# A change to a kernel

A Trainium2 kernel in raw Bass for eight cores. Each change is traced through the code before it is run; then its result is given, and at the end why.

## The inputs

From the reference program:

~~~python
D_MODEL = 1024
BATCH = 8
SEQ = 8192
DEPTH = 1
DEC_BATCH = 16
DEC_SEQ = 32
PAST_LEN = 2048
CHUNK = 64
SGU_CHUNK = 128
N_SGU_HEADS = 4
SGU_WIDTH = D_MODEL // 2
SGU_HEAD_DIM = SGU_WIDTH // N_SGU_HEADS
N_CONV_GROUPS = 4
CONV_WIDTH = D_MODEL // 2
CONV_K = 3
MIX_WIDTH = SGU_WIDTH + CONV_WIDTH
IN_PROJ = 2 * SGU_WIDTH + 3 * CONV_WIDTH
N_MEM = 256
N_MEM_HEADS = 4
MEM_HEAD_DIM = D_MODEL // N_MEM_HEADS
D_FF = -(-8 * D_MODEL // (3 * 256)) * 256
ALPHA = (2.0 * DEPTH) ** 0.25
BETA = (8.0 * DEPTH) ** -0.25
LN_EPS = 1e-5
kernel_name = 'hybrid_sgu_shortconv_memxattn_step'
def setup_inputs(seed: int = 0) -> dict:
    key = jax.random.key(seed)
    ks = iter(jax.random.split(key, 40))
    nrm = lambda shape, scale: jax.random.normal(next(ks), shape, jnp.float32) * scale
    gain = lambda shape: 1.0 + nrm(shape, 0.01)
    L = DEPTH
    return {
        'x_prompt': nrm((BATCH, SEQ, D_MODEL), 1.0),
        'x_sample': nrm((DEC_BATCH, DEC_SEQ, D_MODEL), 1.0),
        'cache_mem_k': nrm((L, DEC_BATCH, N_MEM, N_MEM_HEADS, MEM_HEAD_DIM), 1.0),
        'cache_mem_v': nrm((L, DEC_BATCH, N_MEM, N_MEM_HEADS, MEM_HEAD_DIM), BETA),
        'state_conv': nrm((L, DEC_BATCH, CONV_K - 1, CONV_WIDTH), 1.0),
        'mem_prompt': nrm((BATCH, N_MEM, D_MODEL), 1.0),
        'w_in': nrm((L, D_MODEL, IN_PROJ), D_MODEL ** -0.5),
        'sgu_ln_g': gain((L, N_SGU_HEADS, SGU_HEAD_DIM)),
        'sgu_ln_b': nrm((L, N_SGU_HEADS, SGU_HEAD_DIM), 0.01),
        'w_s': nrm((L, N_SGU_HEADS, SGU_CHUNK, SGU_CHUNK), SGU_CHUNK ** -0.5),
        'b_s': gain((L, N_SGU_HEADS, SGU_CHUNK)),
        'w_conv': nrm((L, CONV_K, CONV_WIDTH), CONV_K ** -0.5),
        'w_out': nrm((L, MIX_WIDTH, D_MODEL), BETA * MIX_WIDTH ** -0.5),
        'ln_mix_g': gain((L, D_MODEL)),
        'ln_mix_b': nrm((L, D_MODEL), 0.01),
        'w_q': nrm((L, D_MODEL, D_MODEL), D_MODEL ** -0.5),
        'w_mem_k': nrm((L, D_MODEL, D_MODEL), D_MODEL ** -0.5),
        'w_mem_v': nrm((L, D_MODEL, D_MODEL), BETA * D_MODEL ** -0.5),
        'w_mem_o': nrm((L, D_MODEL, D_MODEL), BETA * D_MODEL ** -0.5),
        'ln_mem_g': gain((L, D_MODEL)),
        'ln_mem_b': nrm((L, D_MODEL), 0.01),
        'w_gate': nrm((L, D_MODEL, D_FF), D_MODEL ** -0.5),
        'w_up': nrm((L, D_MODEL, D_FF), D_MODEL ** -0.5),
        'w_down': nrm((L, D_FF, D_MODEL), BETA * D_FF ** -0.5),
        'ln_ffn_g': gain((L, D_MODEL)),
        'ln_ffn_b': nrm((L, D_MODEL), 0.01),
    }
~~~

## The kernel

This version passes the check below. Parts that the changes do not touch are left out, as marked.

~~~python
import contextlib
import numpy as np
import concourse.bass as bass
import concourse.mybir as mybir
from concourse.bass_utils import run_bass_kernel_spmd
F32 = mybir.dt.float32
BF16 = mybir.dt.bfloat16
FP16 = mybir.dt.float16
AF = mybir.ActivationFunctionType
ALU = mybir.AluOpType
AX = mybir.AxisListType
D = 1024
DFF = 2816
ALPHA = 2.0 ** 0.25
EPS = 1e-5
NCORES = 8
SEVEN = (1, 2, 6, 7, 5, 3, 4)
PLACE = {i: k for k, i in enumerate(SEVEN)}
FSLOT = {5: 0, 6: 1, 7: 2, 3: 3, 4: 3}
PIECES = ["v0", "v1", "x0", "b0", "x1", "b1", "x2", "b2", "x3", "b3", "o00", "o01", "o10", "o11",
          "a00", "a01", "a10", "a11", "g00", "g01", "g10", "g11"]
MEMORY = ["mk00", "mk01", "mk10", "mk11", "mv00", "mv01", "mv10", "mv11", "q00", "q01", "q10", "q11"]
RM = 5
RF = 7
class Journal:
    def __init__(self):
        self.now = None
        self.source = {}
        self.awaits = {}
    def enter(self, engine, stg):
        self.now = (engine, stg)
    def signalled(self, event):
        if self.now is not None:
            self.source[event] = self.now
            self.awaits.setdefault(self.now, set())
    def awaited(self, event):
        if self.now is not None:
            self.awaits.setdefault(self.now, set()).add(event)
class Sig:
    def __init__(self, sem, known, step, name, journal):
        self.sem = sem
        self.known = known
        self.count = {}
        self.n = 0
        self.step = step
        self.name = name
        self.journal = journal
    def up(self, *key):
        assert key not in self.count, key
        self.n += self.step
        self.count[key] = self.n
        self.journal.signalled((self.name, key))
        return self.sem, self.step
    def at(self, *key):
        self.journal.awaited((self.name, key))
        return self.sem, (1 if self.known is None else self.known[key])
class Banks:
    def __init__(self, tiles, known, emptied):
        self.tiles = tiles
        self.order = []
        self.known = known
        self.emptied = emptied
    def take(self, *key):
        self.order.append(key)
        return self.tiles[(len(self.order) - 1) % len(self.tiles)]
    def before(self, *key):
        i = len(self.order) - 1 - len(self.tiles)
        if i < 0:
            return None
        k = self.order[i]
        return self.emptied[k[1]].at(*k)
    def of(self, *key):
        if self.known is None:
            return self.tiles[0]
        return self.tiles[self.known[key] % len(self.tiles)]
def products():
    out = []
    for a in range(0, 10, 2):
        b = a + 1
        out += [(a, 1), (b, 1), (a, 2), (b, 2), (a, 6), (b, 6), (a, 7), (a, 5), (b, 7), (b, 5), (a, 3), (a, 4), (b, 3), (b, 4)]
    return out + [(10, i) for i in SEVEN]
GUSEQ = products()
GPOS = {x: q for q, x in enumerate(GUSEQ)}
COST = {"xt": 0.44, "v": 1.73, "xin": 1.73, "C": 1.73, "u": 1.73, "B": 1.73, "sg": 0.22, "o": 1.73, "x1t": 0.44, "sc": 1.73, "pt": 0.22,
        "g": 1.73, "x2t": 0.44, "gu": 0.87, "ga": 1.73, "up": 1.73, "pg": 1.0, "mt": 0.44, "kv": 1.73, "kt": 0.44, "q": 0.9, "wq": 0.44,
        "qt": 0.3, "fa": 0.45, "fg": 0.45, "kts": 0.44, "pv": 0.9, "ot": 0.3, "const": 6.0}
SMALL = {"xin": 0.25, "C": 0.25, "u": 0.25, "B": 0.25, "sg": 0.05, "sc": 0.9, "xt": 0.25, "x1t": 0.25, "x2t": 0.25}
def cost(stg):
    if stg is None:
        return 0.0
    if stg[0] == "dn":
        return 1.73 if stg[3] < 2 else 1.3
    if stg[0] == "pd":
        return 1.73 if stg[2] < 2 else 1.3
    if len(stg) > 1 and stg[1] == "S" and stg[0] in SMALL:
        return SMALL[stg[0]]
    return COST.get(stg[0], 0.0)
def weave(first, second):
    def spent(x):
        return x[1] if x[0] is None else cost(x[0])
# ... lines 101 to 115 left out
def lag(t):
    return (None, t)
DELAY = {"vn": 3.2, "cv": 2.8, "st": 1.3, "lm": 2.0, "la": 2.6, "lb": 4.6, "x16": 6.2, "sn": 3.2, "qs0": 1.3, "qm0": 2.1, "qs3": 2.2,
         "qm3": 3.0, "qs1": 1.1, "qm1": 1.9, "qs2": 1.3, "qm2": 2.1, "hs": 3.0, "la3": 0.6, "lb3": 2.6, "ys": 6.0, "s2": 1.8, "s4": 2.5, "T": 1.5}
LATE = {"vector": {"C": 0.9}, "scalar": {"C": 1.9, "sc": 0.8}}
LAGS = {"x1t": (0.0, 1.3, 1.8, 2.5), "x2t": (1.0, 1.0), "ln3": (2, 4, 6, 8, 10)}
def norm_steps(u, li, s, copied=True):
    return [((k, u, li, s, 1) if k == "st" else (k, u, li, s), DELAY[k]) for k in ("st", "lm", "la", "lb") + (("x16",) if copied else ())]
def stages_in(u):
    out = []
    for s in range(4):
        out += [(("v", u, s), 0.0), (("vn", u, s), DELAY["vn"])]
    return out
def stages_mix(u):
    out = []
    for m in range(4):
        out += [(("xin", u, m), 0.0), (("C", u, m), 0.0), (("cv", u, m), DELAY["cv"]), (("sg", u, m), 0.0), (("u", u, m), 0.0), (("B", u, m), 0.0)]
    return out
def stages_out(u):
    out = []
    for s in range(4):
        out += [(("o", u, 0, s), 0.0), (("st", u, "ln1", s, 0), DELAY["st"])]
    for s in range(4):
        out.append((("o", u, 1, s), 0.0))
        out += norm_steps(u, "ln1", s)
    for s in range(4):
        out += [lag(LAGS["x1t"][s]), (("x1t", u, s), 0.0)]
    return out
def stages_att(u):
    out = []
    late = []
    for n in range(2):
        for s in range(4):
            out += [(("sc", u, n, s), 0.0), (("sn", u, n, s), DELAY["sn"])]
            late.append((n, s))
            if len(late) > 2:
                out.append((("pt", u) + late[-3], 0.0))
    return out
def stages_val(u, v):
# ... lines 155 to 164 left out
        vals += norm_steps(u, "ln2", s)
    rows2 = []
    for s in range(2):
        rows2 += [lag(LAGS["x2t"][s]), (("x2t", u, s), 0.0)]
    return out + (weave(vals, rows) if v is not None else vals) + rows2
def stages_turn(t, v):
    out = []
    for s in (2, 3):
        if v is not None:
            out += [(("v", v, s), 0.0), (("vn", v, s), DELAY["vn"])]
        out.append((("x2t", t, s), 0.0))
    return out + [(("T", t), DELAY["T"])]
def stages_gu(t, more):
    out = []
    third = [("ln3", t - 1, s) for s in range(4)]
    if t == 1:
        third.append(("ln3", "S", 0))
    n = 0
    for k, (c, i) in enumerate(GUSEQ):
        p = c // 2
        last = c % 2 == 1 or c == 10
        out.append((("gu", t, c, i), 0.0))
        if last and i in (2, 5, 3, 4):
            q = {2: 0, 5: 3, 3: 1, 4: 2}[i]
            out += [(("qs", t, p, q), DELAY["qs%d" % q]), (("qm", t, p, q), DELAY["qm%d" % q])]
            if i == 4:
                out.append((("hs", t, p), DELAY["hs"]))
        if n < len(third) and k == LAGS["ln3"][n]:
            v, s = third[n][1:]
            n += 1
            out += [(("lm", v, "ln3", s), 0.0), (("la", v, "ln3", s), DELAY["la3"]), (("lb", v, "ln3", s), DELAY["lb3"]), (("ys", v, s), DELAY["ys"])]
        if 30 <= k < 34 and more:
            out.append((("xr", t + 1, k - 30), 0.0))
    return out
def stages_dn(t):
    out = []
    for i in SEVEN:
        for g in range(3):
            out.append((("dn", t, i, g), 0.0))
        if i == 1:
            out += [(("s2", t, k), DELAY["s2"] + 0.7 * k) for k in range(3)]
        elif i == 2:
            out += [(("s4", t, k), DELAY["s4"] + 0.7 * k) for k in range(3)]
    return out
LANES = {
    "tensor": {"F": ("gu", "dn", "ga", "up", "pg", "pd")},
    "vector": {"F": ("gu", "qm", "hs", "s2", "s4", "T", "up", "pg", "fm", "fd", "dn", "pd"), "N": ("st", "lm", "la", "lb"), "S": ("sc", "sn"),
               "V": ("v", "vn")},
    "scalar": {"E": ("x1t", "x2t"), "C": ("xin", "C"), "V": ("vn",), "X": ("x16",), "S": ("sc",), "P": ("pt",), "G": ("gu",),
               "Q": ("qs", "ga", "pg")},
    "gpsimd": {"V": ("v",), "L": ("lm",), "H": ("hs",)},
    "sync": {"F": ("gu", "dn", "fd", "fm"), "Y": ("ys", "xr")},
}
SPENT = {
    "vector": {"v": 1.45, "vn": 0.2, "C": 0.65, "cv": 1.3, "sg": 0.62, "u": 0.62, "B": 0.62, "o": 0.62, "g": 0.62, "st": 0.62, "lm": 0.5, "la": 1.25,
               "lb": 1.25, "sc": 0.62, "sn": 0.8, "gu": 0.62, "qm": 0.6, "hs": 0.37, "s2": 0.65, "s4": 0.65, "T": 2.6, "up": 0.62, "pg": 0.25,
               "fm": 3.0, "fd": 1.7, "kv": 0.62, "pd": 0.62, "const": 8.0},
    "scalar": {"xt": 1.03, "x1t": 1.03, "x2t": 1.03, "x16": 1.05, "vn": 1.5, "xin": 0.6, "C": 0.7, "sc": 1.35, "pt": 0.6, "gu": 0.6, "qs": 0.6,
               "ga": 0.6, "pg": 0.28, "fm": 3.1, "kv": 0.6, "kt": 1.03, "fa": 0.6, "fg": 0.6, "wq": 1.03, "mt": 1.03, "q": 0.6, "qt": 0.6,
               "kts": 1.03, "pv": 0.6, "ot": 0.6},
    "gpsimd": {"v": 1.2, "C": 0.3, "cv": 0.3, "lm": 1.6, "hs": 1.0, "B": 4.0},
    "sync": {},
}
URGENT = {("vector", "la"): 3.0, ("vector", "lb"): 3.0, ("vector", "st"): 7.0, ("vector", "lm"): 1.5, ("vector", "vn"): -2.9, ("vector", "dn"): 9.5,
          ("vector", "s4"): -1.9, ("vector", "sn"): -2.1, ("scalar", "C"): 4.6, ("scalar", "xin"): -1.0, ("scalar", "vn"): -5.0,
          ("scalar", "x1t"): -1.4}
WINDOW = {"tensor": 0.05, "vector": 0.1, "scalar": 0.2, "gpsimd": 0.1, "sync": 0.1}
AHEAD = 26.0
def spent(engine, stg):
    if engine == "tensor":
        return cost(stg)
    if engine == "vector" and stg[0] == "dn":
        return {1: 1.25, 2: 2.5, 6: 1.25, 5: 3.7, 3: 2.5, 4: 2.5}.get(stg[2], 0.0) if stg[3] == 2 else 0.05
    if engine == "vector" and stg[0] == "gu":
        return 0.62 if stg[3] in (2, 5, 4) else 0.02
    return SPENT[engine].get(stg[0], 0.1)
def landing(name):
    return 14.0 if name[:4] == "d_xt" else 4.0 if name[:2] == "d_" else 0.0
def plan(journal, when):
    lanes = {}
    for engine, stg in journal.awaits:
        name = "M"
        for lane, kinds in LANES[engine].items():
            if stg[0] in kinds:
                name = lane
        if name == "N" and stg[2] == "ln3":
            name = "N3"
        lanes.setdefault(engine, {}).setdefault(name, []).append(stg)
    for engine, by in lanes.items():
        for lane in by.values():
            lane.sort(key=lambda stg: when[engine][stg])
    makers = {}
    for item, events in journal.awaits.items():
        makers[item] = [(journal.source[e], landing(e[0])) for e in events if e in journal.source and journal.source[e][1] != item[1] or item[1] != ("const",) and e in journal.source and journal.source[e] != item]
    done = {}
    free = {e: 0.0 for e in lanes}
    at = {e: {lane: 0 for lane in by} for e, by in lanes.items()}
    orders = {e: [] for e in lanes}
    left = sum(len(lane) for by in lanes.values() for lane in by.values())
    ready = {}
    def ready_at(item):
        if item not in ready:
            t = 0.0
            for m, dma in makers[item]:
                if m not in done:
                    return None
                t = max(t, done[m] + (dma or (0.32 if m[0] == "tensor" else 0.15)))
            ready[item] = t
        return ready[item]
    def pick(e):
        heads = []
        for lane, i in at[e].items():
            if i < len(lanes[e][lane]):
                stg = lanes[e][lane][i]
                t = ready_at((e, stg))
                key = when[e][stg] + URGENT.get((e, stg[0]), 0.0)
                heads.append((None if t is None else max(t, free[e]), key, lane, stg))
        able = [h for h in heads if h[0] is not None]
        if not able:
            return None
        if e == "tensor":
            low = min(h[1] for h in heads)
            able = [h for h in able if h[1] <= low + AHEAD] or []
            if not able:
                return None
        first = min(h[0] for h in able)
        return min((h for h in able if h[0] <= first + WINDOW[e]), key=lambda h: h[1])
    best = {e: None for e in lanes}
    stale = set(lanes)
    while left:
        for e in stale:
            best[e] = pick(e)
        live = [e for e in best if best[e] is not None]
        assert live, {e: [(lane, lanes[e][lane][i]) for lane, i in at[e].items() if i < len(lanes[e][lane])] for e in lanes}
        e = min(live, key=lambda x: best[x][0])
        t, _, lane, stg = best[e]
        at[e][lane] += 1
        free[e] = t + spent(e, stg)
        done[(e, stg)] = free[e]
        orders[e].append(stg)
        left -= 1
        stale = set(lanes)
    return orders
def build(NT):
    _, _, journal, when = program(NT, None, None)
    orders = plan(journal, when)
    _, known, _, _ = program(NT, None, orders)
    return program(NT, known, orders)[0]
def program(NT, known, orders):
    journal = Journal()
    nc = bass.Bass("TRN2", target_bir_lowering=False)
    SEQ = NT * 512
    S = "S"
    def din(name, shape, dt=F32):
        return nc.dram_tensor(name, shape, dt, kind="ExternalInput").ap()
    def dout(name, shape, dt=F32):
        return nc.dram_tensor(name, shape, dt, kind="ExternalOutput").ap()
    xp = din("x_prompt", [SEQ, D])
    xs = din("x_sample", [64, D])
    xpt = din("x_prompt_t", [NT, 2, 128, 2048])
    xst = din("x_sample_t", [128, 512])
    ckt = din("cache_k_t", [2, 128, 2048])
    cvt = din("cache_v_p", [2, 128, 2048])
    memt = din("mem_prompt_t", [128, 2048])
    small = din("small_t", [128, 32])
    sgu_g = din("sgu_ln_g", [1, 512])
    sgu_b = din("sgu_ln_b", [1, 512])
    w_st = din("w_s_t", [128, 512])
    w_sst = din("w_s_sample_t", [64, 256])
    b_s = din("b_s", [1, 512])
    b_ss = din("b_s_sample", [1, 256])
    w_open = din("w_open", [len(PIECES[:14] + MEMORY), 128, 2048])
    w_mo = din("w_mem_o", [2, 128, 4096])
    w_gu = din("w_gate_up", [11, 128, 4096])
    w_down = din("w_down", [11, 128, 2048])
    ln_g = [din("ln_mix_g", [1, D]), din("ln_mem_g", [1, D]), din("ln_ffn_g", [1, D])]
    ln_b = [din("ln_mix_b", [1, D]), din("ln_mem_b", [1, D]), din("ln_ffn_b", [1, D])]
    yp = dout("y_prompt", [SEQ, D])
    ys = dout("y_sample", [64, D])
    mk_o = dout("mem_k_prompt_t", [128, 2048])
    mv_o = dout("mem_v_prompt_t", [128, 2048])
    cvp_o = dout("conv_prompt", [2, 512])
    cvs_o = dout("conv_sample", [4, 512])
    sv_o = dout("sgu_v_sample", [64, 512])
    wscM = nc.dram_tensor("wscM", [len(PIECES), 128, 2048], BF16, kind="Internal").ap()
    wscG = nc.dram_tensor("wscG", [39, 128, 2048], FP16, kind="Internal").ap()
    wscD = nc.dram_tensor("wscD", [21, 128, 2048], FP16, kind="Internal").ap()
    MI = {n: i for i, n in enumerate(PIECES)}
    with contextlib.ExitStack() as st:
        def T(name, shape, dt):
            return st.enter_context(nc.sbuf_tensor(name, shape, dt))
        mring = T("mring", [128, RM, 2048], BF16)
# ... lines 357 to 392 left out
        banks = [st.enter_context(nc.psum_tensor("bank%d" % i, [128, 512], F32)) for i in range(8)]
# ... lines 394 to 406 left out
        KT = x2flat[:, 0:2048].rearrange("p (k t) -> p k t", k=8)
        VT = x2flat[:, 2048:4096].rearrange("p (k t) -> p k t", k=8)
# ... lines 409 to 428 left out
        def mslot(n):
            return mring[:, n % RM, :]
        def fslot(n):
            return fring[:, (n % RF) * 2048:(n % RF + 1) * 2048]
        def gslot(c):
            return fring[:, ((c + 2) % 3) * 4096:((c + 2) % 3 + 1) * 4096].rearrange("p (q k a n) -> p q k a n", q=4, k=4, a=2)
        def quarter(c, i):
            j = {1: 0, 2: 2, 4: 3}[i]
            return fring[:, ((c + 2) % 3) * 4096 + j * 1024:((c + 2) % 3) * 4096 + (j + 1) * 1024]
        def summed(c, i, n):
            o = (c % 2) * 4096 + FSLOT[i] * 1024
            return form[:, o:o + n]
        DORDER = (6, 2, 3, 4, 5, 0, 1)
        def dslot(c):
            return fslot(DORDER[c % 7])
        sigs = {}
        def sig(name, step=1):
            sigs[name] = Sig(st.enter_context(nc.semaphore(name)), None if known is None else known[name], step, name, journal)
            return sigs[name]
# ... lines 448 to 476 left out
        BM = Banks(banks[4:8], None if known is None else known["BM"],
                   {"xt": s_xT, "v": s_vb, "xin": s_xin, "C": s_cx, "sg": s_tb, "u": s_mix, "B": s_mix, "o": s_res, "x1t": s_xT,
                    "sc": s_exp, "pt": s_PT, "g": s_res, "x2t": s_x2T, "cst": s_dc, "mt": s_copy, "kv": s_dc, "kt": s_copy,
                    "wq": s_copy, "fa": s_copy, "fg": s_copy, "tail": s_copy})
        BF = Banks(banks[0:4], None if known is None else known["BF"],
                   {"cst": s_dc, "xt": s_xT, "v": s_vb, "xin": s_xin, "C": s_cx, "sg": s_tb, "u": s_mix, "B": s_mix, "o": s_res,
                    "x1t": s_xT, "q": s_copy, "qt": s_copy, "kts": s_copy, "sc": s_exp, "pt": s_PT, "pv": s_copy, "ot": s_copy,
                    "g": s_res, "x2t": s_x2T, "ga": s_silu, "up": s_hq, "pg": s_hq, "pd": s_res})
        LAST = NT - 1
        OPEN = PIECES[:14] + MEMORY + PIECES[14:]
        NOPEN = len(OPEN)
        def mi(u, name):
            return OPEN.index(name) if u == 0 else NOPEN + (u - 1) * len(PIECES) + PIECES.index(name)
        MLIST = [(0, n) for n in OPEN] + [(u, n) for u in range(1, NT) for n in PIECES]
# ... lines 491 to 506 left out
        def mnext(u, name):
            n = mi(u, name) + RM
            return n if n < len(MLIST) else None
        ENDS = {"v": lambda k: ["v0", "v1"] if k[2] == 3 else [], "C": lambda k: ["x%d" % k[2]], "B": lambda k: ["b%d" % k[2]],
# ... lines 511 to 515 left out
        def ended(k):
            kind, u = k[0], k[1]
            if u == S:
                return ENDS0[kind](k) if kind in ENDS0 else []
            if u == 0:
                if kind == "kv" and k[4] == 1:
                    return ["m%s%d%d" % ("kv"[k[2]], k[3], h) for h in range(2)]
                if kind == "wq" and k[4] == 1:
                    return ["q%d%d" % (k[2], k[3])]
                if kind in ENDS0:
                    return []
            return ENDS[kind](k) if kind in ENDS else []
        def piece(t, k):
            return (t - 1) * 60 + k
        def formed(e):
            for j in (5, 6, 7, 3):
                e.wait_ge(*d_form[j][0].at("g", 10))
                e.wait_ge(*d_form[j][1].at("g", 9))
        def formed_down(e):
            for j in (5, 6, 7, 4):
                e.wait_ge(*d_sumd[j][1].at(9))
                e.wait_ge(*d_sumd[j][0].at(10))
        def kept(e):
            for c in (8, 9, 10):
                e.wait_ge(*d_pg[c % 3].at("g", c, 4))
        def fsource(k):
            if k < 39:
                return wscG[k] if k < 38 else wscG[k][:, 0:1024]
            i, g = divmod(k - 39, 3)
            return wscD[i * 3 + g] if g < 2 else wscD[i * 3 + g][:, 0:1536]
        def fdone(t, k):
            if k < 39:
                return fps.at(t, "gu", *GUSEQ[min(2 * k + 1, 76)])
            i, g = divmod(k - 39, 3)
            return fps.at(t, "dn", SEVEN[i], g)
        GROUPS = ((0, 1, 2, 3), (4, 5, 6, 7), (8, 9, 10))
        ORDER = [(("const",), 0.0)]
# ... lines 553 to 565 left out
        for w in range(2):
            for n in range(2):
                ORDER += [(("kv", 0, w, n, mc), 0.0) for mc in range(2)]
            if w == 0:
                ORDER += [(("x16", 0, "ln1", 0), 0.0), (("x16", 0, "ln1", 1), 1.0)]
                for s in range(4):
                    ORDER.append((("x1t", 0, s), 0.0))
                    ORDER.append((("x16", 0, "ln1", s + 2) if s < 2 else ("x16", S, "ln1", 0), 0.5) if s < 3 else (("x1t", S, 0), 0.0))
        for dh in range(2):
            for rh in range(2):
# ... lines 576 to 583 left out
        for n in range(2):
# ... lines 585 to 590 left out
            if n == 0:
                ORDER += [(("pv", S, i), 0.0) for i in range(2)] + [(("ot", S), 0.0), (("g", S, 0, 0), 0.0), (("st", S, "ln2", 0, 0), 1.3)]
                ORDER += [(("g", S, 1, 0), 0.0)] + norm_steps(S, "ln2", 0, False) + [(("x16", S, "ln2", 0), 6.2)]
        ORDER += [(("x2t", S, 0), 0.0), (("x16", 0, "ln2", 0), 0.5), (("x16", 0, "ln2", 1), 1.5)]
        for s in range(4):
            ORDER += [(("x2t", 0, s), 0.0)] + ([(("x16", 0, "ln2", s + 2), 0.5)] if s < 2 else [])
        first = []
        for c in range(11):
            for F in range(2):
                first += [(("ga", 0, c, F), 0.0), (("up", 0, c, F), 0.0)]
            first += [(("pg", S, c), 0.0), (("fm", c), 1.0)]
        ORDER += weave(first, stages_in(1) + stages_mix(1) + stages_out(1) if NT > 1 else [])
        first = []
        for g in range(3):
            for n in range(2):
                for v in (0, S):
                    for s in range(4 if v == 0 else 1):
                        first += [(("pd", v, g, n, s), 0.0)] + ([(("st", v, "ln3", s, n), 1.3)] if g == 2 else [])
            first += [(("fd", c), 0.0) for c in GROUPS[g]]
        ORDER += weave(first, stages_att(1) + stages_val(1, 2 if NT > 2 else None) if NT > 1 else [])
# ... lines 611 to 622 left out
        ORDER.append((("tail", LAST), 0.0))
        when = {}
        POS = {}
        behind = 0.0
        for stg, delay in ORDER:
            behind += cost(stg)
            POS[stg] = behind
            when[stg] = behind + delay
        def before(stg, later, gap=0.02):
            if later in when:
                when[stg] = min(when[stg], when[later] - gap)
        COPIED = [stg for stg, _ in ORDER if stg[0] in ("x1t", "x2t")]
        for i, stg in enumerate(COPIED[2:]):
            w = ("x16", stg[1], "ln1" if stg[0] == "x1t" else "ln2", stg[2])
            when[w] = max(when[w], when[COPIED[i]] + 0.3)
        for stg, _ in reversed(ORDER):
            k = stg[0]
            if k == "x16":
                before(stg, ("x1t" if stg[2] == "ln1" else "x2t", stg[1], stg[3]))
            elif k == "lb":
                before(stg, ("ys", stg[1], stg[3]) if stg[2] == "ln3" else ("x16",) + stg[1:])
# ... lines 644 to 647 left out
        for stg, _ in ORDER:
# ... lines 649 to 654 left out
            elif stg[0] == "T":
                before(stg, ("gu", stg[1], 0, 6))
        TAKERS = [stg for stg, _ in ORDER if stg[0] in ("xt", "v", "xin", "C", "sg", "u", "B", "o", "x1t", "sc", "pt", "g", "x2t") and stg[1] != S]
        for i, stg in enumerate(TAKERS[:-4]):
            if stg[0] == "v":
                before(("vn",) + stg[1:], TAKERS[i + 4], 0.3)
        LINE = [(when[stg], stg) for stg, _ in ORDER]
        def due(engine):
            late = LATE.get(engine, {})
            return {stg: t + i * 1e-6 + (0.0 if len(stg) > 1 and stg[1] in (0, S) else late.get(stg[0], 0.0)) for i, (t, stg) in enumerate(LINE)}
        DUE = {e: due(e) for e in ("tensor", "vector", "scalar", "gpsimd", "sync")}
        for i, (stg, _) in enumerate(ORDER):
            DUE["tensor"][stg] = POS[stg] + i * 1e-6
        def walk(engine):
            if orders is not None:
                line = orders[engine]
            elif engine == "tensor":
                line = [stg for stg, _ in ORDER]
            else:
                line = sorted(DUE[engine], key=DUE[engine].get)
            for stg in line:
                journal.enter(engine, stg)
                yield stg
            journal.now = None
        def size(u):
            return (64, 1, 64) if u == S else (128, 4, 512)
        def full(u):
            return fps if u == S else mps
        def bankset(u):
            return BF if u == S else BM
        def rowsT(u):
            return xT_s if u == S else xT
        def mixed(u):
            return mixT_s if u == S else mixT
        def res(u, s):
            return xres_s if u == S else xres[u % 2][:, s, :]
        def si(u, s):
            return 4 if u == S else s
        GROUPED = [(v, m) for m in range(4) for v in (0, S)] + [(u, m) for u in range(1, NT) for m in range(4)]
        def past(u, m, by=1):
            i = GROUPED.index((u, m)) - by
            return GROUPED[i] if i >= 0 else None
        def cxi(u, m):
            return GROUPED.index((u, m)) % 2
        NORMED = [(0, "ln1", s) for s in range(4)] + [(S, "ln1", 0)] + [(S, "ln2", 0)] + [(0, "ln2", s) for s in range(4)]
        for u in range(1, NT):
            NORMED += [(u, li, s) for li in ("ln1", "ln2") for s in range(4)]
        def xi(u, li, s):
            return NORMED.index((u, li, s))
        def turned(u, li, s):
            return full(u).at(u, "x1t" if li == "ln1" else "x2t", s)
        SOFT = [(S, b, n) for b in range(2) for n in range(2)] + [(u, n, s) for u in range(NT) for n in range(2) for s in range(4)]
        def soft(u, a, b, by=2):
            i = SOFT.index((u, a, b)) - by
            return SOFT[i] if i >= 0 else None
        def psoft(u, a, b):
            return SOFT.index((u, a, b)) % 2
        VSEQ = [(0, 0), (0, 1), (0, 2), (0, 3), (S, 0)] + [(u, s) for u in range(1, NT) for s in range(4)]
        def vbuf(u, s):
            return VSEQ.index((u, s)) % 2
        def vpast(u, s):
            i = VSEQ.index((u, s)) - 2
            return VSEQ[i] if i >= 0 else None
        def foldk(k):
            return (0,) + k
        def tensor_program(e):
            def room(pool, *key):
                got = pool.before(*key)
                if got is not None:
                    e.wait_ge(*got)
            def turn8(pool, key, src, SP, ident, sig_, dt, n=8):
                b = pool.take(*key)
                room(pool, *key)
                v = b[:].bitcast(dt)
                for c in range(n):
                    r = e.transpose(v[:, c * SP:(c + 1) * SP], src[:, c * 128:(c + 1) * 128], ident[0:SP, 0:SP])
                r.then_inc(*sig_.up(*key))
            seen = set()
            def have(u, name):
                n = mi(u, name)
                if n in seen:
                    return
                seen.add(n)
                if u == 0 and name[0] in "ag":
                    e.wait_ge(*s_copy.at(0, "f" + name[0], int(name[1]), int(name[2]), 3))
                else:
                    e.wait_ge(*(d_mo if n < NOPEN else d_m)[n % RM].at(n))
            fseen = set()
            def fhave(t, k):
                n = piece(t, k)
                if n not in fseen:
                    fseen.add(n)
                    e.wait_ge(*d_f[n % RF].at(t, k))
                return fslot(n)
            for stg in walk("tensor"):
                kind = stg[0]
                u = stg[1] if len(stg) > 1 else None
# ... lines 752 to 814 left out
                elif kind == "o":
# ... lines 816 to 826 left out
                    r.then_inc(*ps.up(*key))
                elif kind == "x1t":
                    if u in (0, S):
                        e.wait_ge(*s_dc.at("identb"))
                    e.wait_ge(*s_x16.at(u, "ln1", stg[2]))
                    turn8(pool, key, x16[xi(u, "ln1", stg[2]) % 2][0:SP, :], SP, identb, ps, BF16)
                elif kind == "x2t":
                    e.wait_ge(*s_x16.at(u, "ln2", stg[2]))
                    turn8(pool, key, x16[xi(u, "ln2", stg[2]) % 2][0:SP, :].bitcast(FP16), SP, identh, ps, FP16)
# ... lines 836 to 851 left out
                elif kind == "q":
                    dh, rh = stg[2:]
                    if dh == 0 and rh == 0:
                        e.wait_ge(*s_xT.at(S, "x1t", 0))
                    have(0, "q%d%d" % (dh, rh))
                    p = mslot(mi(0, "q%d%d" % (dh, rh)))
# ... lines 858 to 916 left out
                elif kind == "sc":
                    n, s = stg[2:]
                    have(u, "a%d0" % n)
                    have(u, "a%d1" % n)
                    e.wait_ge(*s_xT.at(u, "x1t", s))
                    b = pool.take(*key)
                    room(pool, *key)
# ... lines 924 to 956 left out
                elif kind == "g":
# ... lines 958 to 967 left out
                    r.then_inc(*mps.up(*key))
                elif kind in ("ga", "up"):
                    c, F = stg[2:]
                    mat = int(kind == "up")
                    if kind == "ga" and F == 0:
                        e.wait_ge(*d_fo[c % 3].at("gu", c))
                        if c == 0:
                            e.wait_ge(*s_x2T.at(0, "x2t", 3))
                    b = BF.take(*key)
                    room(BF, *key)
                    for k in range(8):
                        r = e.matmul(b[:], lhsT=gslot(c)[:, (k // 4) * 2 + F, k % 4, mat, :], rhs=x2T[:, k, :], start=(k == 0), stop=(k == 7))
                    r.then_inc(*fps.up(*key))
                elif kind == "pg":
                    c = stg[2]
                    if c == 0:
                        e.wait_ge(*s_x2T.at(S, "x2t", 0))
                    b = BF.take(*key)
                    room(BF, *key)
# ... lines 987 to 991 left out
                    r.then_inc(*fps.up(*key))
                elif kind == "pd":
                    g, n, s = stg[2:]
                    if u == 0 and n == 0 and s == 0:
                        for c in GROUPS[g]:
                            e.wait_ge(*d_fd[c % 7].at("dn", c))
                        if g == 0:
                            e.wait_ge(*s_hq.at(0, "up", 10, 1))
                            e.wait_ge(*s_hq.at(S, "pg", 10))
                    b = BF.take(*key)
                    room(BF, *key)
# ... lines 1003 to 1008 left out
                    r.then_inc(*fps.up(*key))
                elif kind == "gu":
                    t, c, i = stg[1:]
                    q = GPOS[(c, i)]
# ... lines 1013 to 1016 left out
                    if i == 1:
                        if c >= 2:
                            e.wait_ge(*s_snap.at(t, c - 2, 3))
                        elif t == 1:
                            e.wait_ge(*s_res.at(S, "pd", 2, 1, 0))
                        else:
                            e.wait_ge(*s_res.at(t - 1, "dn", 3, c))
                        if c == 0:
                            e.wait_ge(*s_x2T.at(t, "x2t", 1))
                    elif i == 2:
                        if c >= 2:
# ... lines 1028 to 1044 left out
                    for mat in range(2):
                        for k in range(4):
                            r = e.matmul(b[:, mat * 256:(mat + 1) * 256], lhsT=w[:, k * 256 + mat * 128:k * 256 + (mat + 1) * 128], rhs=x[:, k, :],
                                         start=(fresh and mat == 0 and k == 0), stop=(k == 3), skip_group_check=True)
                    r.then_inc(*fps.up(t, "gu", c, i))
                elif kind == "dn":
                    t, i, g = stg[1:]
# ... lines 1052 to 1100 left out
        def vector_program(e):
            def tt(out, a, b, op, s, *key):
                e.tensor_tensor(out=out, in0=a, in1=b, op=op).then_inc(*s.up(*key))
            def stats(li, u, s, n, SP):
                e.bn_stats(out=stl[int(li[2]) - 1][0:SP, si(u, s), n * 6:(n + 1) * 6],
                           in_=res(u, s)[0:SP, n * 512:(n + 1) * 512]).then_inc(*s_st.up(u, li, s, n))
            def addres(b, u, s, n, SP, first, key):
                x = res(u, s)[0:SP, n * 512:(n + 1) * 512]
                if first:
                    e.scalar_tensor_tensor(out=x, in0=x, scalar=ALPHA, in1=b[0:SP, :], op0=ALU.mult, op1=ALU.add).then_inc(*s_res.up(*key))
                else:
                    e.tensor_tensor(out=x, in0=b[0:SP, :], in1=x, op=ALU.add).then_inc(*s_res.up(*key))
            for stg in walk("vector"):
# ... lines 1114 to 1183 left out
                elif kind == "sg":
# ... lines 1185 to 1194 left out
                    BS = Bss if u == S else Bsb
# ... lines 1196 to 1217 left out
                elif kind == "st":
                    li, s, n = stg[2:]
                    if li == "ln3":
                        e.wait_ge(*s_res.at(u, "pd", 2, n, s))
                    else:
                        e.wait_ge(*s_res.at(u, "o" if li == "ln1" else "g", n, s))
# ... lines 1224 to 1273 left out
                elif kind == "up":
                    c, F = stg[2:]
                    e.wait_ge(*fps.at(*key))
                    e.wait_ge(*s_silu.at(0, "ga", c, F))
                    tt(hT[:, F * 11 + c, :], BF.of(*key)[:], sgx, ALU.mult, s_hq, *key)
                elif kind == "pg":
                    c = stg[2]
                    e.wait_ge(*s_silu.at(*key))
                    tt(hT_s.rearrange("p (f c) t -> p f c t", f=2)[:, :, c, :], BF.of(*key)[:, 128:256].rearrange("p (f t) -> p f t", f=2),
                       sg_s[:, 0:128].rearrange("p (f t) -> p f t", f=2), ALU.mult, s_hq, *key)
                elif kind == "fm":
                    c = stg[1]
                    g = gslot(c)
                    b11, b12, b21, b22 = [g[:, j].rearrange("p k a n -> p (k a n)") for j in range(4)]
                    e.wait_ge(*d_fo[c % 3].at("gu", c))
                    for i in (5, 6, 7, 3):
                        if c > 1:
# ... lines 1291 to 1304 left out
                elif kind == "fd":
# ... lines 1306 to 1308 left out
                    def made(i):
                        return summed(c, i, 512)
                    for i in (5, 6, 7, 4):
# ... lines 1312 to 1319 left out
                        else:
                            e.wait_ge(*s_sum.at("d", c, 6))
                            tt(made(4), b21, made(6), ALU.subtract, s_sum, "d", c, 4)
                elif kind == "pd":
                    g, n, s = stg[2:]
                    e.wait_ge(*fps.at(*key))
                    if g:
                        e.wait_ge(*s_res.at(u, "pd", g - 1, n, s))
                    else:
                        e.wait_ge(*s_x16.at(u, "ln2", s))
                    addres(BF.of(*key), u, s, n, SP, g == 0, key)
                elif kind == "T":
                    t = u
                    b11, b12, b21, b22 = x2T[:, 0:4, 0:256], x2T[:, 0:4, 256:512], x2T[:, 4:8, 0:256], x2T[:, 4:8, 256:512]
                    e.wait_ge(*s_x2T.at(t, "x2t", 3))
                    if t == 1:
                        e.wait_ge(*fps.at(S, "pd", 2, 1, 0))
                    tt(Tb[:, 0], b12, b11, ALU.subtract, s_T, t, 1)
                    e.wait_ge(*s_T.at(t, 1))
# ... lines 1339 to 1341 left out
                    tt(Tb[:, 2], b21, Tb[:, 1], ALU.subtract, s_T, t, 4)
                elif kind == "gu":
                    t, c, i = stg[1:]
                    if i in (2, 5, 4):
                        q, j = {2: (0, 1), 5: (3, 5), 4: (2, 6)}[i]
                        b = banks[2 + c % 2]
                        x = snap[:, q, :, c % 2, :]
                        e.wait_ge(*fps.at(t, "gu", c, i))
                        e.wait_ge(*s_snap.at(t, c, j))
                        tt(x, b[:].rearrange("p (a t) -> p a t", a=2), x, ALU.add, s_add, t, c, i)
# ... lines 1352 to 1411 left out
        def scalar_program(e):
            def copy(out, in_, s, *key, scale=1.0):
                e.activation(out=out, in_=in_, func=AF.Copy, scale=scale).then_inc(*s.up(*key))
            def eight(b, SP, dt, n=8):
                return b[:].bitcast(dt)[:, 0:n * SP].rearrange("p (c t) -> p c t", c=n)
            for stg in walk("scalar"):
# ... lines 1418 to 1420 left out
                if u is not None and kind not in ("fm", "fd"):
                    SP, ns, Tn = size(u)
                    pool, ps = bankset(u), full(u)
                if kind == "x1t":
                    s = stg[2]
                    e.wait_ge(*ps.at(*key))
                    copy(rowsT(u)[:, :, s * SP:(s + 1) * SP], eight(pool.of(*key), SP, BF16), s_xT, *key)
                elif kind == "x2t":
                    s = stg[2]
                    e.wait_ge(*ps.at(*key))
                    if u not in (0, S) and s == 0:
                        if u == 1:
                            e.wait_ge(*fps.at(0, "up", 10, 1))
                        else:
                            e.wait_ge(*fps.at(u - 1, "gu", 10, 4))
                    copy((x2T_s if u == S else x2T)[:, :, s * SP:(s + 1) * SP], eight(pool.of(*key), SP, FP16), s_x2T, *key)
                elif kind == "x16":
# ... lines 1438 to 1528 left out
                elif kind == "ot":
                    e.wait_ge(*fps.at(*key))
                    copy(oT_s, eight(BF.of(*key), 64, BF16), s_copy, *key)
                elif kind == "ga":
                    c, F = stg[2:]
                    e.wait_ge(*fps.at(*key))
                    if c or F:
                        e.wait_ge(*s_hq.at(0, "up", *((c, 0) if F else (c - 1, 1))))
                    e.activation(out=sgx, in_=BF.of(*key)[:], func=AF.Silu).then_inc(*s_silu.up(*key))
                elif kind == "pg":
                    c = stg[2]
                    e.wait_ge(*fps.at(*key))
                    if c:
                        e.wait_ge(*s_hq.at(S, "pg", c - 1))
                    e.activation(out=sg_s[:, 0:128], in_=BF.of(*key)[:, 0:128], func=AF.Silu).then_inc(*s_silu.up(*key))
                elif kind == "gu":
                    t, c, i = stg[1:]
                    if i in (1, 6, 5, 3):
                        q = {1: 0, 6: 2, 5: 3, 3: 1}[i]
                        e.wait_ge(*fps.at(t, "gu", c, i))
                        if c > 1 and c % 2 == 0:
                            e.wait_ge(*s_hq.at(t, c // 2 - 1, q))
                        elif c == 0 and t > 1:
                            e.wait_ge(*s_hq.at(t - 1, 5, q))
                        elif c == 0 and i == 1:
                            e.wait_ge(*s_hq.at(S, "pg", 10))
                            formed(e)
                            formed_down(e)
# ... lines 1557 to 1568 left out
        def gpsimd_program(e):
            def load(n):
                e.dma_start(out=mslot(n), in_=w_open[n]).then_inc(*d_mo[n % RM].up(n))
            def xrows(u):
                for h in range(2):
                    e.dma_start(out=xT[:, h * 4:(h + 1) * 4, :].rearrange("p k t -> p (k t)"), in_=xpt[u, h]).then_inc(*d_xt[h].up(u))
            def refill(stg):
                for name in (ended(stg) if len(stg) > 1 else ()):
                    if stg[1] not in (0, S):
                        continue
                    n = mi(0, name)
                    if n + RM < NOPEN and OPEN[n + RM][0] not in "ag":
                        e.wait_ge(*mdone(n))
                        if name in PIECES:
                            e.wait_ge(*d_ms[n % RM].at(n))
                        load(n + RM)
            def gload(c):
                if c == 0:
                    e.wait_ge(*fps.at(S, "pv", 1))
                elif c < 3:
                    e.wait_ge(*mps.at(0, "fg", 1, 1, 3))
                else:
                    e.wait_ge(*fps.at(S, "pg", c - 3))
                    e.wait_ge(*s_sum.at("g", c - 3, 3))
                    e.wait_ge(*d_pg[c % 3].at("g", c - 3, 4))
                e.dma_start(out=fring[:, ((c + 2) % 3) * 4096:((c + 2) % 3 + 1) * 4096], in_=w_gu[c]).then_inc(*d_fo[c % 3].up("gu", c))
            def dload(c):
                if c == 0:
                    e.wait_ge(*fps.at(S, "pv", 1))
                elif c < 7:
                    b = 8 + (c - 1) // 2
                    e.wait_ge(*fps.at(S, "pg", b))
                    e.wait_ge(*s_sum.at("g", b, 3))
                    e.wait_ge(*d_pg[b % 3].at("g", b, 4))
                else:
                    e.wait_ge(*fps.at(S, "pd", 0, 1, 0))
                    e.wait_ge(*s_sum.at("d", c - 7, 4))
                    e.wait_ge(*d_plain[c % 7].at(c - 7))
# ... lines 1607 to 1701 left out
        def sync_program(e):
            def fload(n):
                t, k = 1 + n // 60, n % 60
                if t >= NT:
                    return
                src = fsource(k)
                if n == 39:
                    formed_down(e)
                    for c in range(4, 11):
                        e.wait_ge(*d_plain[c % 7].at(c))
                e.dma_start(out=fslot(n)[:, 0:src.shape[-1]], in_=src).then_inc(*d_f[n % RF].up(t, k))
            def keep(name):
                n = mi(0, name)
                if name[0] in "ag":
                    e.wait_ge(*s_copy.at(0, "f" + name[0], int(name[1]), int(name[2]), 3))
                else:
                    e.wait_ge(*(d_mo if n < NOPEN else d_m)[n % RM].at(n))
                e.dma_start(out=wscM[MI[name]], in_=mslot(n)).then_inc(*d_ms[n % RM].up(n))
            def xload(u, s):
                rows = xs if u == S else xp[u * 512 + s * 128:u * 512 + (s + 1) * 128, :]
                e.dma_start(out=res(u, s)[0:64] if u == S else res(u, s), in_=rows).then_inc(*d_x[8 if u == S else (u % 2) * 4 + s].up(u, s))
            for stg in walk("sync"):
# ... lines 1724 to 1759 left out
                elif kind == "fm":
                    c = stg[1]
                    if c == 0:
                        e.dma_start(out=lng[2][:], in_=ln_g[2][0:1, :].to_broadcast([128, D])).then_inc(*d_ln[2].up("g"))
                        e.dma_start(out=lnb[2][:], in_=ln_b[2][0:1, :].to_broadcast([128, D])).then_inc(*d_ln[2].up("b"))
                        if NT > 1:
                            for s in range(4):
                                xload(1, s)
                    e.wait_ge(*d_fo[c % 3].at("gu", c))
                    for i in (1, 2, 4):
                        q = GPOS[(c, i)]
# ... lines 1771 to 1776 left out
                elif kind == "fd":
# ... lines 1778 to 1786 left out
                    if c in (7, 10) and NT > 1:
# ... lines 1788 to 1790 left out
                        for n in ((0, 1, 5, 6) if c == 7 else (2, 3, 4)):
                            held = [x for x in range(11) if DORDER[x % 7] == n][-1]
                            e.wait_ge(*fps.at(S, "pd", held // 4, 1, 0))
                            e.wait_ge(*s_sum.at("d", held, 4))
                            e.wait_ge(*d_plain[held % 7].at(held))
# ... lines 1796 to 1856 left out
            def _(e):
                tensor_program(e)
            @block.vector
            def _(e):
                vector_program(e)
            @block.scalar
            def _(e):
                scalar_program(e)
            @block.gpsimd
            def _(e):
                gpsimd_program(e)
            @block.sync
            def _(e):
                sync_program(e)
# ... lines 1871 to 1874 left out
_CACHE = {}
def _get_nc(NT):
    if NT not in _CACHE:
        _CACHE[NT] = build(NT)
    return _CACHE[NT]
# ... lines 1880 to 1882 left out
    def piece(name):
        k = int(name[-1])
        if name[0] in "xb":
            w = np.stack([w_in[:, c0 + k * 128:c0 + (k + 1) * 128].reshape(8, 128, 128) for c0 in ((2048, 1536) if name[0] == "x" else (1024, 0))], 2)
        else:
            w, c0 = (w_in, 512) if name[0] == "v" else ({"o": w_out, "mk": w_mk, "mv": w_mv, "q": w_q}[name[:-2]], int(name[-2]) * 512)
            w = w[k * 512:(k + 1) * 512, c0:c0 + 512].reshape(4, 128, 512)
        return np.moveaxis(w, 1, 0).reshape(128, 2048)
# ... lines 1891 to 1895 left out
    gu = np.stack([f(inputs[n][0]).reshape(2, 4, 128, 11, 2, 128) for n in ("w_gate", "w_up")], 6)
# ... lines 1897 to 1925 left out
def run(inputs, NT):
# ... lines 1927 to 1929 left out
    R = res.results
# ... lines 1931 to 1939 left out
def kernel(**inputs):
    return run(inputs, 16)
~~~

## The check

Each version is built for the chip and then run in the instruction-level simulator with its race detector on. The run must end, and the outputs must be finite and agree with the reference within bounds. A version can fail by a data race, a semaphore race, a deadlock, NaN or inf, wrong values, a read of memory that it has not written, or a refusal by the build. The simulator fills memory that was never written with NaN and refuses most reads of bytes that still belong to an earlier tile. The race detector takes semaphore waits and drains, with what follows from them, as order. Queue order serves between TensorE's matmuls and transposes, except in the row-tile case below; on another engine it does not order a compute instruction's write after an earlier compute instruction's read, whatever the distance. It also counts as data races, when nothing orders them, two engines on one PSUM bank and 32-partition quadrant, reads included; two matmuls from different row tiles of one tiling mode into one bank and quadrant; and two Pool instructions in which different Q7 cores both read or both write the same 16 partitions, the cores being counted from each operand's start partition. A wait on an engine's compute instruction covers its earlier compute instructions. Most reads of SBUF or PSUM bytes last written under another tensor's name are refused, padding included.

## Change 1, to the kernel above

~~~diff
--- before.py
+++ after.py
@@ -207,7 +207,7 @@
             out += [(("s4", t, k), DELAY["s4"] + 0.7 * k) for k in range(3)]
     return out
 LANES = {
-    "tensor": {"F": ("gu", "dn", "ga", "up", "pg", "pd")},
+    "tensor": {"F": ("gu", "dn", "ga", "up", "pg", "pd"), "E": ("x1t", "x2t")},
     "vector": {"F": ("gu", "qm", "hs", "s2", "s4", "T", "up", "pg", "fm", "fd", "dn", "pd"), "N": ("st", "lm", "la", "lb"), "S": ("sc", "sn"),
                "V": ("v", "vn")},
     "scalar": {"E": ("x1t", "x2t"), "C": ("xin", "C"), "V": ("vn",), "X": ("x16",), "S": ("sc",), "P": ("pt",), "G": ("gu",),
~~~

### Trace

1. The diff has one hunk. In `LANES["tensor"]`, lane `"E": ("x1t", "x2t")` is added beside `"F"`. It touches no shape, buffer or semaphore declaration. It touches the order in which `plan` places the tensor stages `x1t` and `x2t`, and through that the rotations `BM` (banks 4 to 7) and `BF` (banks 0 to 3).

2. Lane mechanics. `plan` starts each stage in lane `"M"` and renames it where `stg[0] in kinds`. Before, the transposes sat in `M` with `v`, `xin`, `o`, `sc`, `pt` and `g`, in fixed sequence. Now `pick("tensor")` has three heads. It takes the earliest that can start, within 0.05, by key. The order inside `E` still follows `when["tensor"]`. What is new is that M and E can swap.

3. Does the naming of banks stay consistent? `take` appends to `self.order` and returns `tiles[(len-1) % 4]`. `of` uses `self.known[key] % 4`. `build` runs `program(NT, None, orders)` to obtain `known`, then builds with the same orders, so writer and reader name the same bank. Semaphore counts are renewed the same way. Consistent.

4. Can a copy overwrite data still being read? Scalar `x1t` writes `xT` after only `ps.at(*key)`. Its transpose waits on `s_x16.at(u, "ln1", s)`, which comes after the `o` results; those need `mixT`, and so the products that read `xT`. For `x2t` of unit 0, the KT/VT bytes in `x2flat` are read by the folds. `x16` ln2 follows `g`, whose weights come through `have` and `s_copy.at(0,"fg",...)`. For later units, `fps.at(0, "up", 10, 1)` (unit 1) or `fps.at(u - 1, "gu", 10, 4)` (the units after it) stands at s = 0 and scalar lane E keeps s = 1..3 behind it. Data order is carried by semaphores.

5. Does `plan` know the room waits of the new order? `room` waits on `self.emptied[k[1]].at(*k)` with i = `len(self.order) - 1 - 4`. `plan` takes its dependencies from the journal of the first program, where `orders` is None and tensor walks `ORDER`. Those waits belong to the old take sequence. With the old lanes, all BM takes lay in M, so old and final sequences agreed. Now they need not.

6. A place of swap, with numbers. After `ORDER += [(("x2t", 0, s)...` comes unit 1's `v(1,0..3)`, all on BM. Old sequence: X0 X1 X2 X3 V0 V1 V2 V3. Journalled room waits: V0 on X0, V1 on X1, V2 on X2, V3 on X3. In `plan`, V0 may start once X0 is copied, while X1 to X3 still wait for their `x16` rows. A permitted sequence is X0 V0 X1 V1 X2 V2 X3. Its real room waits are V1 on the take before X0, X2 on the take at X0's index, V2 on V0, X3 on X1.

7. Is V2 waiting on V0 harmless? V0 is emptied by `s_vb`, after statistics and a normalisation (`DELAY["vn"]` 3.2). `plan` believes V2 only needs X2 copied. Scalar has `"E"` and `"V"` as separate lanes, so it may place the X3 copy before `vn` of V0 when that is not ready. If scalar does the emptying, the loop is: tensor V2 waits for `vn(1,0)`, scalar's queue is at the X3 copy, that waits for tensor X3, which sits behind V2. The lines that increment `s_vb` are left out; vector, scalar and gpsimd all have work for these stages.

8. Middle trip: units ≥ 1. `stages_out` gives x1t0..3, then `stages_att` gives sc00, sc01, sc02, pt00. `sc(u,0,0)` can precede x1t(u,2), since its journalled room is x1t(u,0). With x1t0 x1t1 sc00 x1t2 sc01 x1t3 sc02, the real room of sc02 is sc00 through `s_exp`, where `plan` used x1t2. Scalar lanes `E` and `G` and vector lane `F` may hold work of later tensor stages in front of that `sc` work. The exposure recurs each unit.

9. Last trips: `stages_turn` alternates v(v,2), x2t(t,2), v(v,3), x2t(t,3). Old C(v,0) waits for x2t(t,2), so M runs at most a few takes past E, enough to shift the rotation. When v is None, nothing of that kind is swapped here. BF: `ga` waits for `s_x2T.at(0,"x2t",3)`, behind x2t(S,0) in lane E, so F does not swap with the sample's transpose.

10. Could the fault show as a bank conflict? Every take still waits for its real predecessor's emptying, in the final order. Such a wait can be late or circular, but the bank is not left unguarded. The planner has no acyclicity check over the final waits.

11. Weighing: data and bank order close. What stays open is that fixed queues on five engines are derived from stale room waits. A cycle is schedule-dependent, yet there are many places for it. Forecast: deadlock. A pass would mean every shifted `room` wait happens to precede its consumers.

Verdict before the run: it deadlocks (chance of passing: 32 in 100).

### Result

The version deadlocked.

~~~text
DeadlockException: Deadlock detected!
simulate(): machine quiescent with 5 timeline(s) still parked — deadlock:
  Core 0: ACT waits for PE, PE waits for ACT.
  Core 0: ACT is stuck at I-36349 (EventSemaphore, just before kernel.py:1414): mps (Sem100) is 175 and must be >= 176. PE I-2921 (Matmult, kernel.py:730) would add 1, but comes 8 instructions after I-2913, where PE is stuck; 900 more instructions would add to it.
  Core 0: PE is stuck at I-2913 (EventSemaphore, just before kernel.py:730): a_vb (Sem105) is 9 and must be >= 10. ACT I-36357 (Activation, kernel.py:1456) would add 1, but comes 8 instructions after I-36349, where ACT is stuck; 55 more instructions would add to it.
  Core 0: SP is stuck at I-42511 (EventSemaphore, just before kernel.py:1838): mps (Sem100) is 175 and must be >= 177. PE I-2921 (Matmult, kernel.py:730) would add 1, but comes 8 instructions after I-2913, where PE is stuck; 900 more instructions would add to it.
  Core 0: DVE is stuck at I-26657 (EventSemaphore, just before kernel.py:1112): fps (Sem101) is 120 and must be >= 121. PE I-2928 (Matmult, kernel.py:1007) would add 1, but comes 15 instructions after I-2913, where PE is stuck; 1580 more instructions would add to it.
  Core 0: PL is stuck at I-41021 (EventSemaphore, just before kernel.py:1669): v_ve (Sem122) is 16 and must be >= 17. DVE I-26719 (TensorScalarPtr, kernel.py:1233) would add 1, but comes 62 instructions after I-26657, where DVE is stuck; 178 more instructions would add to it.
~~~

## Trying a fix

Steps 5 and 7 found it: a stale room wait. PE waits at kernel.py:730 for a_vb 10, incremented by ACT I-36357. ACT, eight instructions ahead, waits for mps 176 from PE I-2921, behind that wait. The planner must derive rooms from the takes it has placed.

~~~diff
--- before.py
+++ after.py
@@ -28,6 +28,10 @@
         self.source = {}
         self.awaits = {}
+        self.takes = {}
     def enter(self, engine, stg):
         self.now = (engine, stg)
+    def took(self, pool, event):
+        if self.now is not None:
+            self.takes.setdefault(self.now, []).append((pool, event))
     def signalled(self, event):
         if self.now is not None:
@@ -63,4 +67,7 @@
     def take(self, *key):
         self.order.append(key)
+        s = self.emptied.get(key[1])
+        if s is not None:
+            s.journal.took(self, (s.name, key))
         return self.tiles[(len(self.order) - 1) % len(self.tiles)]
     def before(self, *key):
@@ -69,5 +76,6 @@
             return None
         k = self.order[i]
-        return self.emptied[k[1]].at(*k)
+        s = self.emptied[k[1]]
+        return s.sem, (1 if s.known is None else s.known[k])
     def of(self, *key):
         if self.known is None:
@@ -259,4 +267,5 @@
     done = {}
     free = {e: 0.0 for e in lanes}
+    held = {}
     at = {e: {lane: 0 for lane in by} for e, by in lanes.items()}
     orders = {e: [] for e in lanes}
@@ -272,4 +281,21 @@
             ready[item] = t
         return ready[item]
+    def room_at(item):
+        t = 0.0
+        mine = {}
+        for pool, _ in journal.takes.get(item, ()):
+            line = held.get(pool, [])
+            n = mine.get(pool, 0)
+            mine[pool] = n + 1
+            i = len(line) + n - len(pool.tiles)
+            if i < 0 or i >= len(line):
+                continue
+            m = journal.source.get(line[i])
+            if m is None or m[1] == ("const",) and item[1] == ("const",):
+                continue
+            if m not in done:
+                return None
+            t = max(t, done[m] + (landing(line[i][0]) or 0.15))
+        return t
     def pick(e):
         heads = []
@@ -278,4 +304,7 @@
                 stg = lanes[e][lane][i]
                 t = ready_at((e, stg))
+                if t is not None:
+                    r = room_at((e, stg))
+                    t = None if r is None else max(t, r)
                 key = when[e][stg] + URGENT.get((e, stg[0]), 0.0)
                 heads.append((None if t is None else max(t, free[e]), key, lane, stg))
@@ -303,4 +332,6 @@
         done[(e, stg)] = free[e]
         orders[e].append(stg)
+        for pool, event in journal.takes.get((e, stg), ()):
+            held.setdefault(pool, []).append(event)
         left -= 1
         stale = set(lanes)
~~~

A tensor stage is now placed only after the stage that empties its real predecessor in the bank rotation, so the five queues have a common order and the printed loop cannot arise. Lane E stays. The risk is that the greedy choice blocks itself, which the assertion on live would report at build, or that a left-out wait depends on the old order of the transposes. Both seem less likely than a pass. Chance of passing: 77 in 100.

The patched version was refused by the build.

~~~text
AssertionError: {'tensor': [('M', ('v', 1, 3)), ('E', ('x2t', 0, 3)), ('F', ('ga', 0, 0, 0))], 'vector': [('M', ('C', 1, 0)), ('V', ('v', 1, 3)), ('N', ('st', 1, 'ln1', 0, 0)), ('S', ('sc', 1, 0, 0)), ('F', ('up', 0, 0, 0)), ('N3', ('st', 0, 'ln3', 0, 0))], 'scalar': [('V', ('vn', 1, 2)), ('C', ('xin', 1, 0)), ('M', ('tail', 15)), ('X', ('x16', 1, 'ln1', 0)), ('E', ('x2t', 0, 3)), ('S', ('sc', 1, 0, 0)), ('P', ('pt', 1, 0, 0)), ('Q', ('ga', 0, 0, 0)), ('G', ('gu', 1, 0, 1))], 'gpsimd': [('M', ('fm', 0)), ('V', ('v', 1, 3)), ('L', ('lm', 1, 'ln1', 0)), ('H', ('hs', 1, 0))], 'sync': [('M', ('v', 1, 3)), ('F', ('fm', 0)), ('Y', ('ys', 0, 0))]}
  line 1958, in run: nc = _get_nc(NT)
  line 1909, in _get_nc: _CACHE[NT] = build(NT)
  line 341, in build: orders = plan(journal, when)
[cut]
~~~

### A second try, on top of the first

The run shows that the first patch fell short: the cause held, and the planner, now aware of the real rooms, stops instead of emitting the loop. The message, cut at its end, leaves `M` at v(1,3) and `E` at x2t(0,3). Three transposes of unit 0 are placed, likely all after v(1,2), so both heads find its bank four takes back. Scalar still heads at vn(1,2). Vector lane `V` heads at v(1,3); its vn(1,2) is sorted behind that (delay 3.2 against cost 1.73), and scalar likely needs it. The greedy choice thus moved a room closer than the lanes allow. A repair must admit a transpose only once the other stages in the pool's last three takes have been emptied. This guards every kind of stage, where reordering `vn` would mend one.

~~~diff
--- before.py
+++ after.py
@@ -298,5 +298,12 @@
             t = max(t, done[m] + (landing(line[i][0]) or 0.15))
         return t
-    def pick(e):
+    def settled(item):
+        for pool, _ in journal.takes.get(item, ()):
+            for event in held.get(pool, [])[1 - len(pool.tiles):]:
+                m = journal.source.get(event)
+                if event[1][1] not in ("x1t", "x2t") and m is not None and m not in done:
+                    return False
+        return True
+    def pick(e, level=0):
         heads = []
         for lane, i in at[e].items():
@@ -307,4 +314,6 @@
                     r = room_at((e, stg))
                     t = None if r is None else max(t, r)
+                if e == "tensor" and lane == "E" and level < 2 and not settled((e, stg)):
+                    t = None
                 key = when[e][stg] + URGENT.get((e, stg[0]), 0.0)
                 heads.append((None if t is None else max(t, free[e]), key, lane, stg))
@@ -312,5 +321,5 @@
         if not able:
             return None
-        if e == "tensor":
+        if e == "tensor" and level == 0:
             low = min(h[1] for h in heads)
             able = [h for h in able if h[1] <= low + AHEAD] or []
@@ -325,4 +334,8 @@
             best[e] = pick(e)
         live = [e for e in best if best[e] is not None]
+        for level in (1, 2):
+            if not live:
+                best["tensor"] = pick("tensor", level)
+                live = [x for x in best if best[x] is not None]
         assert live, {e: [(lane, lanes[e][lane][i]) for lane, i in at[e].items() if i < len(lanes[e][lane])] for e in lanes}
         e = min(live, key=lambda x: best[x][0])
~~~

A transpose can no longer pull a later take onto a bank whose emptying waits behind that take, so both heads should not block together. Where nothing can start, the planner first drops the `AHEAD` bound and then the new rule, still honouring real rooms. The risks are another blocked choice, again an assertion, and a left-out wait that relied on the old order of transposes; the first run never got far enough to show the latter. Chance of passing: 76 in 100.

The patched version passed the check.

The pass confirms that planning on real rooms, with transposes held back, builds and runs without the cycle; the patched version was not run on a chip. It cures the fault and adds no wait, but gives up some swaps. `settled` and the levels were not tested apart. The second cause guesses at left-out lines: "sorted behind that" also rests on `weave`. "This guards every kind of stage" is too wide: only lane `E` is checked, and level 2 lifts the check there.

## Why change 1 failed

A planned order can be unsafe when the planner does not know the waits that this order itself creates. `take` and `before` derive each `room` wait from the final sequence of takes, four back. Before the change lane `M` held all of `BM`'s takes in the order of `ORDER`, so the journalled rooms were the final ones.

From the code and message, the waits are truly circular, so a chip would hang too.

The trace in hindsight. The forecast was right, by the right cause. Step 5 decided it, and step 7 found the kind of loop that the message names. The instance differs: the held tensor stage is a transpose, not V2, and scalar is at the copy of that same transpose.

Step 6's count of the shifted rotation holds: in X0 V0 X1 V1 X2 V2 X3, four takes before V1 is the take before X0, four before X2 is X0, four before V2 is V0 and four before X3 is X1. The first message does not show that its place, unit 1's first `v` stages, is where the run stopped. With real rooms in the planner, though, the first try stopped there, at v(1,3) and x2t(0,3): knowing the rooms was not enough for a greedy choice, and the patched version also holds transposes back.

Steps 7 and 8 rested on left-out scalar lines; the message settles that ACT increments `a_vb`. That this is the semaphore behind `s_vb` is inferred, since its declaration is left out. No run shows step 8's `sc` swap.

To carry over. When a change lets a planner reorder stages that share a rotating bank pool, check whether the planner's dependencies were journalled under the new order; room waits taken from the old order can leave the engines' fixed queues in a cycle. A greedy planner that knows the real rooms can still block itself, so check its choices too.
